# Hybrid block: three mixers, routed 32-expert layer and gated token embeddings

A Trainium2 kernel in Tile, and a series of changes to it. Each change is traced through the code, then its result is given.

The kernel normalizes and projects 1024 tokens in eight tiles of 128, runs its mixers and the output projection with its residual, and routes each token to experts. Fp32 operands are split into high and low fp16 parts, and `mm3` adds three products of them in PSUM. In the last phase a loop of 31 steps and the code after it walk the 32 experts, whose results go to `ys`, while `PLAN` slots in the steps of `Gate` tiles 0 to 4: gather, add, normalize, gate, scale by `fg`, and send to `out`. Under `tc.manual_schedule(engines=FOUR)` the four compute queues follow the order of the code. Apart from pairs of TensorE instructions, tracked tile accesses order each dependent pair through semaphore waits, except the pairs named in `tc.declare_no_dep`.

## The inputs

The reference program's inputs, by name, type and shape:

~~~text
x: float32 [1, 1024, 1024]
p: float32 [1, 1, 1024, 256]
norm1_g: float32 [1, 1024]
w_in: float32 [1, 1024, 3208]
conv_w: float32 [1, 4, 768]
conv_b: float32 [1, 768]
igate_b: float32 [1, 4]
fgate_b: float32 [1, 4]
mnorm_g: float32 [1, 384]
sb_out_g: float32 [1, 384]
sgu_ln_g: float32 [1, 256]
sgu_ln_b: float32 [1, 256]
sgu_w: float32 [1, 4, 128, 128]
sgu_b: float32 [1, 4, 128]
sgu_out_g: float32 [1, 256]
w_out: float32 [1, 1024, 1024]
norm2_g: float32 [1, 1024]
router_gw: float32 [1, 1024, 4]
router_gb: float32 [1, 4]
router_ew: float32 [1, 1024, 32]
router_eb: float32 [1, 32]
w_gate: float32 [1, 32, 1024, 256]
w_up: float32 [1, 32, 1024, 256]
w_down: float32 [1, 32, 256, 1024]
ple_norm_g: float32 [1, 1024]
ple_gate_w: float32 [1, 1024, 1024]
ple_proj_w: float32 [1, 256, 1024]
final_g: float32 [1024]
~~~

## The kernel

This version passes the check below. Parts that the changes do not touch are left out, as marked.

~~~python
import math
from contextlib import ExitStack
import concourse.bass as bass
import concourse.tile as tile
from concourse import mybir
from concourse.bass import ds
from concourse.masks import make_identity
from concourse._compat import with_exitstack
F32 = mybir.dt.float32
F16 = mybir.dt.float16
I32 = mybir.dt.int32
AF = mybir.ActivationFunctionType
OP = mybir.AluOpType
AX = mybir.AxisListType
PSUM = bass.MemoryType.PSUM
DRAM = bass.MemoryType.DRAM
P = 128
S = 1024
D = 1024
NT = S // P
KT = D // P
EPS = 1e-6
SW = 64.0
ISW = 1.0 / SW
HA = 6
DA = 64
WA = HA * DA
HM = 4
DM = 96
WM = HM * DM
WU = 256
NG = 4
CQA, CKA, CVA = 0, 384, 768
CQB, CKB, CVB, COB = 1152, 1536, 1920, 2304
CUC = 2696
NE = 32
EPG = 8
DE = 256
CAP = 128
BIG = 1 << 20
ZCLAMP = 40.0
NB = WM + 8
NWS2 = 5
NWS3 = 4
EARLY = 8
NX = 3
HS = 16.0
CUT = 320
NDW = 2
NYO = 2
GW = {6: (0,), 7: (1,), 8: (2,), 9: (3,), 10: (4,)}
GLAG = 1
TAIL = 4
RANK = 2
SETS = (9, 30)
TILES = ((10, 13), (14, 17), (17, 20), (21, 24), (25, 28))
AFTER = (8, 12, 14, 19, 23, 28, 30)
from collections import defaultdict
_p = defaultdict(list)
def add(k, *ops): _p[k] += ops
for t, (L, C) in enumerate(TILES):
    add((L, "turned"), ("load", t))
    add((L + 1, "late"), ("add", t))
    add((L + 2, "mid"), ("rms", t))
    add((L + 2, "late"), ("norm", t))
    add((L + 2, "mid"), ("embed", t))
    add((C, "up"), ("turned", t))
    for i in range(2):
        add((C + i, "mm"), ("mm", t, i))
        add((C + i, "emb"), ("emb", t, i))
        add((C + i, "gate"), ("gate", t, i), ("square", t, i), ("gained", t, 512 * i, 512 * i + 512))
    add((C + 2, "mid"), ("out", t))
    add((C + 2, "gate"), ("send", t))
add((30, "turned"), ("load", 5))
PLAN = dict(_p)
KEEP = lambda e: min(8, max(0, e - 4))
HALVES = {3: (0,), 4: (1,), 5: (2,), 6: (3,), 7: (4, 5), 8: (6, 7)}
FOUR = {mybir.EngineType.PE, mybir.EngineType.Activation, mybir.EngineType.DVE, mybir.EngineType.Pool}
@with_exitstack
def hybrid_kernel(ctx, tc, x, p, norm1_g, w_in, conv_w, conv_b, igate_b, fgate_b, mnorm_g, sb_out_g,
                  sgu_ln_g, sgu_ln_b, sgu_w, sgu_b, sgu_out_g, w_out, norm2_g,
                  router_gw, router_gb, router_ew, router_eb, w_gate, w_up, w_down,
                  ple_norm_g, ple_gate_w, ple_proj_w, final_g, out, dbg=None, stop=99):
    nc = tc.nc
    dbg = dbg or {}
    def pool(c, name, bufs=1, side="left", space=None):
        kw = {"space": space} if space is not None else {"side": side, "reuse_waits": "tile"}
        return c.enter_context(tc.tile_pool(name=name, bufs=bufs, **kw))
    const = pool(ctx, "const")
# ... lines 90 to 92 left out
    jk = const.tile([P, D], F16, name="jk")
    turn = {}
    def bank(which, name, dt=F32, n=512):
        i = turn.get(which, 0)
        turn[which] = i + 1
        b = which[i % len(which)]
        return ps.tile([P, n], dt, tag="b" + b, name=name)
    def tap(name, view, src):
        if name in dbg:
            nc.sync.dma_start(view(dbg[name]), src)
    def rows(src, n):
        return bass.AP(tensor=src.tensor, offset=src.offset, ap=[[0, P], [1, n]])
    def rsq(ms, n, cnt, name, tag):
        a = small.tile([P, n], F32, name=name + "a", tag=tag + "a")
        nc.vector.tensor_scalar(a, ms, 1.0 / cnt, EPS, op0=OP.mult, op1=OP.add)
        r = small.tile([P, n], F32, name=name + "r", tag=tag + "r")
        nc.gpsimd.tensor_tensor(r, a, nhalf[:, :n], op=OP.pow)
        return r
    def rnorm(src, n, name, tag):
        ms = small.tile([P, 1], F32, name=name, tag=tag + "m")
        nc.scalar.activation(jk[:, :n], src, AF.Square, accum_out=ms)
        return rsq(ms, 1, n, name, tag)
    def split(hi, lo, src, scale):
        nc.scalar.activation(hi, src, AF.Copy, scale=scale)
        nc.vector.scalar_tensor_tensor(lo, src, scale, hi, op0=OP.mult, op1=OP.subtract)
    def mm3(o, a, w, first, last):
        nc.tensor.matmul(o, a[0], w[0], start=first, stop=False)
        nc.tensor.matmul(o, a[0], w[1], start=False, stop=False)
        nc.tensor.matmul(o, a[1], w[0], start=False, stop=last)
    nc.scalar.preload_act_table_set("natural_log_exp_and_others")
    nhalf = const.tile([P, 8], F32, name="nhalf")
    nc.vector.memset(nhalf, -0.5)
    ident = const.tile([P, P], F32, name="ident")
    make_identity(nc, ident)
    identh = const.tile([P, P], F16, name="identh")
    nc.vector.tensor_copy(identh, ident)
    negm = const.tile([P, P], F16, name="negm")
    nc.vector.memset(negm, 0.0)
    nc.gpsimd.affine_select(negm, negm, pattern=[[-1, P]], compare_op=OP.is_gt, fill=-60000.0,
                            base=0, channel_multiplier=1)
    wc = const.tile([P, 2 * P], F32, name="wc")
    COLS = wc[:, P:].rearrange("p (n t h) -> p n t h", n=4, h=HM)
# ... lines 135 to 138 left out
    tri = const.tile([P, P], F16, name="tri")
    nc.vector.memset(tri, 1.0)
    nc.gpsimd.affine_select(tri, tri, pattern=[[1, P]], compare_op=OP.is_gt, fill=0.0,
                            base=0, channel_multiplier=-1)
    ones = const.tile([P, P], F16, name="ones")
    nc.vector.memset(ones, 1.0)
    one1 = const.tile([P, 1], F32, name="one1")
    nc.vector.memset(one1, 1.0)
    gv = const.tile([P, 2, 64], F32, name="gv")
    gates = gv[:, 0].rearrange("p (q t h) -> p q t h", q=2, h=HM)
    vec = gv[:, 1]
    zqk = dram.tile([2 * WM, S], F32, name="zqk")
    zvb = dram.tile([S, HM * (DM + 1)], F32, name="zvb")
    zob = dram.tile([S, WM], F32, name="zob")
    zyc = dram.tile([S, WU], F32, name="zyc")
    mxd = dram.tile([NT * HM, P], F32, name="mxd")
    dcd = dram.tile([NT * HM, 1], F32, name="dcd")
    hn2s = dram.tile([S, 2 * D], F16, name="hn2s")
    h2s = dram.tile([S, D], F32, name="h2s")
    perm = dram.tile([S, 4], I32, name="perm")
    tab = dram.tile([S * NE, 4], I32, name="tab")
    ys = dram.tile([2 * S, D], F32, name="ys")
    arena = pool(ctx, "arena").tile([P, 36 * S], F16, name="arena")
# ... lines 162 to 172 left out
        def __init__(self, **tags):
            self.tags, self.n = tags, dict.fromkeys(tags, 0)
        def tile(self, shape, dt, tag, name=None, bufs=None):
            offs = self.tags[tag]
            self.n[tag] += 1
            return view(offs[(self.n[tag] - 1) % len(offs)], shape, dt)
# ... lines 179 to 183 left out
    def awake(n, which="7"):
        pz = bank(which, f"awake{n}")
        for _ in range(n):
            nc.tensor.matmul(pz[:, :P], tri, ones, start=True, stop=True)
    def load_w(name, cols, tag="wst"):
        n = sum(c[1] for c in cols)
        wh = wp.tile([P, KT, NB], F16, "wh")
        wl = wp.tile([P, KT, NB], F16, "wl")
        parts = []
        def fetch():
# ... lines 194 to 196 left out
            st = wp.tile([P, 2, NB], F32, tag)
# ... lines 198 to 206 left out
    def split_w(W):
        def lo(h, l, st):
            nc.vector.scalar_tensor_tensor(l, st, SW, h, op0=OP.mult, op1=OP.subtract)
            W[3]()
# ... lines 211 to 216 left out
        lo(*W[2][-1])
    def proj(name, m, n, ops, halves=True):
        pz = bank("012", name)
        for k in range(KT):
# ... lines 221 to 225 left out
    def projT(name, W, c0, m, half):
        sl = slice(half * 512, half * 512 + 512)
        return proj(name, m, 512, lambda k: ([w[:, k, c0:c0 + m] for w in W[:2]], (hTh[:, k, sl], hTl[:, k, sl])))
    def projN(name, W, n, t, halves=True):
        sl = slice(t * P, t * P + P)
        return proj(name, P, n, lambda k: ((hTh[:, k, sl], hTl[:, k, sl]), [w[:, k, :n] for w in W[:2]]), halves)
    cR = ExitStack()
    yap = pool(ctx, "yap", 1, "right")
    ya = yap.tile([P, NT, WA], F32, name="ya")
    wop = pool(cR, "wop", 1, "right")
    woh = wop.tile([P, KT, D], F16, name="woh")
    wol = wop.tile([P, KT, D], F16, name="wol")
    gy = wop.tile([P, D], F32, name="gy")
# ... lines 239 to 246 left out
    V = vp.tile([P, NT, HA, 2, DA], F16, name="V")
    def qk_out(QK, qp, kp, half):
        QH, QL, KS = QK
        A, B = slice(0, 64), slice(64, 128)
        sl = slice(half * 512, half * 512 + 512)
        if qp is not None:
            for q, R in ((0, A), (1, B)):
                nc.scalar.activation(QH[R, q, sl], qp[R], AF.Copy, scale=ISW)
# ... lines 255 to 266 left out
    def proj_qk(j, W, QK, *halves):
        for half in halves:
            yield projT(f"pq{j}{half}", W, 0, P, half), lambda pz: qk_out(QK, pz, None, half)
            yield projT(f"pk{j}{half}", W, P, P, half), lambda pz: qk_out(QK, None, pz, half)
    def qk_tiles(j):
        if j % 2:
            return [wol[:, 2 * n:2 * n + 2] for n in range(3)]
        return [qkp.tile([P, 2, S], F16, name=f"{n}{j}", tag=n) for n in ("QH", "QL", "KS")]
    QKS = [qk_tiles(0)]
    with ExitStack() as cx:
        xp = pool(cx, "xp", 3, "right")
        g1 = xp.tile([P, D], F32, name="g1", bufs=1)
        vrow = xp.tile([64, P], F32, name="vrow", bufs=1)
        nc.vector.memset(vrow, 0.0)
        xs, rs = {}, {}
        def load(t):
            xs[t] = xp.tile([P, D], F32, name=f"x{t}", tag="x")
            nc.sync.dma_start(xs[t], x[0, t * P:(t + 1) * P, :])
        def root(t):
            rs[t] = rnorm(xs[t], D, f"r1_{t}", "n1")
        def norm(t):
            nc.vector.scalar_tensor_tensor(xs[t], xs[t], rs[t], g1, op0=OP.mult, op1=OP.mult)
# ... lines 289 to 298 left out
        def values(t):
            *_, pz = projN(f"pv{t}", WV, WA, t)
            return pz
        def values_out(t, pz):
            split(V[:, t, :, 0, :], V[:, t, :, 1, :], pz[:, :WA].rearrange("p (h d) -> p h d", d=DA), ISW)
        loads = [(vrow[16:40], conv_w[0].rearrange("j (k c) -> (j k) c", c=P)),
                 (vrow[40:46], conv_b[0].rearrange("(k c) -> k c", c=P)), (vrow[46:50], sgu_b[0]),
                 (gy[:, 0:WA], rows(sb_out_g, WA)), (gy[:, WA:WA + WM], rows(mnorm_g, WM)),
                 (gy[:, WA + WM:], rows(sgu_out_g, WU)),
                 (lgb[:, 0], rows(sgu_ln_g, WU)), (lgb[:, 1], rows(sgu_ln_b, WU))]
        def others_turned():
            pv = bank("56", "pvec")
            nc.tensor.transpose(pv[:, :64], vrow, ident[:64, :64])
            nc.vector.tensor_copy(vec, pv[:, :64])
            pt = bank("56", "psw")
# ... lines 314 to 316 left out
        sw = xp.tile([P, NG, P], F32, name="sw", bufs=1)
        load(0)
        nc.scalar.dma_start(g1, rows(norm1_g, D))
        with tc.manual_schedule(engines=FOUR):
            awake(48)
            WV = load_w("wv", [(CVA, WA)], "wst4")
# ... lines 323 to 333 left out
            for t in range(NT):
# ... lines 335 to 346 left out
                if 0 < t < 5:
                    if t == 1:
                        nc.gpsimd.dma_start(vrow[50:58], ple_norm_g[0].rearrange("(k c) -> k c", c=P))
                    for o, src in loads[2 * t - 2:2 * t]:
                        nc.gpsimd.dma_start(o, src)
# ... lines 352 to 368 left out
    fresh = []
    state = {"conv": 0, "gates": 0, "sgu": 0, "wvb": 0, "vb": 0}
    quick = []
    def advance(gens=side):
        for g in list(gens):
            if next(g, side) is side:
                gens.remove(g)
    def sgu(i):
        u, vt = uv[:, i, 0], uv[:, i, 1].rearrange("p (g d) -> p g d", g=NG)
        st = u2.tile([P, NG, 6], F32, name=f"st{i}", tag="st")
        mv = u2.tile([P, NG, 2], F32, name=f"mv{i}", tag="mv")
# ... lines 380 to 384 left out
        vn = wp.tile([P, NG, 64], F32, "vn")
# ... lines 386 to 393 left out
        for g in range(NG):
            nc.tensor.matmul(pm[:, g * 64:(g + 1) * 64], swT[:, g], vn[:, g], start=True, stop=True)
        yield
        yc = u2.tile([P, WU], F32, name=f"yc{i}", tag="yc")
# ... lines 398 to 414 left out
    def proj_uv(a, W):
        for t in range(NT):
            yield projN(f"puv{a}{t}", W, WU, t, False), lambda pz: uv_out(pz, a, t)
# ... lines 418 to 427 left out
    def ob_out(pz, t):
        zr = wp.tile([P, HM * (DM + 1)], F32, "zr")[:, :WM]
# ... lines 430 to 440 left out
    def proj_ob(W):
        for t in range(NT):
            yield projN(f"pob{t}", W, WM + 8, t), lambda pz: ob_out(pz, t)
    def vb_out(pz, t):
        zr = wp.tile([P, HM, DM + 1], F32, "zr")
# ... lines 446 to 450 left out
    def proj_vb(W):
        for t in range(NT):
            yield projN(f"pvb{t}", W, WM, t), lambda pz: vb_out(pz, t)
    cxs = {}
    def conv_out(pz, jj, half):
        if half == 0:
            cxs[jj] = ev.tile([P, S + 3], F32, name=f"cx{jj}", tag="cx")
# ... lines 458 to 463 left out
        ca = ev.tile([P, S], F32, name=f"ca{jj}", tag="ca", bufs=3)
# ... lines 465 to 470 left out
        sg = ev.tile([P, S], F32, name=f"cs{jj}", tag="ca", bufs=3)
# ... lines 472 to 484 left out
    def gate_rows():
        R = NT * HM
        gr = su.tile([R, 5, P], F32, name="gr")
        li, lf, ga, m0, nm = (gr[:, n] for n in range(5))
        e1, e2, e3 = lf, ga, m0
        gb = su.tile([R, 4], F32, name="gb")
# ... lines 491 to 493 left out
        mi = su.tile([1, 2 * R + HM], F32, name="mi")
# ... lines 495 to 541 left out
    def w_out_all():
        def fetch(k):
            st = wp.tile([P, D], F32, "wo")
            nc.sync.dma_start(st, w_out[0, k * P:(k + 1) * P, :])
            return st
# ... lines 547 to 552 left out
    class Step:
        def __init__(self, h, i):
            self.h, self.i, self.n = h, i, (i + 1) * P
        def scores(self):
            QH, QL, KS = QKS[self.h // 2]
# ... lines 558 to 569 left out
        def clamp(self):
            self.w = 512 if self.n <= 512 else S
            self.zc = at.tile([P, self.w], F32, name=f"zc{self.h}{self.i}", tag=f"zc{self.w}")
            for s0, m, pz in self.z:
                nc.vector.tensor_scalar(self.zc[:, s0:s0 + m], pz[:, :m], 0.125, ZCLAMP, op0=OP.mult, op1=OP.min)
        def softplus(self):
            self.sp = at.tile([P, self.w], F32, name=f"sp{self.h}{self.i}", tag=f"sp{self.w}", bufs=1)
            nc.scalar.activation(self.sp[:, :self.n], self.zc[:, :self.n], AF.Exp)
            nc.scalar.activation(self.sp[:, :self.n], self.sp[:, :self.n], AF.Ln, bias=one1)
# ... lines 579 to 583 left out
        def weights(self):
            nc.scalar.activation(self.zc[:, :self.n], self.zc[:, :self.n], AF.Exp)
# ... lines 586 to 594 left out
        def high(self):
            self.a = []
            for s, (m, pt) in enumerate(self.t):
                ah = at.tile([P, 512], F16, name=f"ah{self.h}{self.i}{s}", tag="ah", bufs=3)
                nc.scalar.activation(ah[:, :m * P], pt[:, :m * P], AF.Copy)
                self.a.append(ah)
        def low(self):
            for s, (m, pt) in enumerate(self.t):
                al = at.tile([P, 512], F16, name=f"al{self.h}{self.i}{s}", tag="al", bufs=3)
# ... lines 604 to 617 left out
        def norm(self):
            i = self.i
            r = rnorm(ya[:, i], WA, f"ra{i}", "na")
            yield
            nc.vector.scalar_tensor_tensor(ya[:, i], ya[:, i], r, gy[:, 0:WA], op0=OP.mult, op1=OP.mult)
            tap("y", lambda d: d[i * P:(i + 1) * P, 0:WA], ya[:, i])
    bc = lambda a, n: a.unsqueeze(2).to_broadcast([P, HM, n])
    v97 = lambda a: a[:, :HM * 97].rearrange("p (h d) -> p h d", d=97)
    class Rows:
        def __init__(self, c):
            self.c, self.sl, self.early, self.po = c, slice(c * P, c * P + P), c < 2, {}
        def tile(self, shape, tag, bufs=1):
            if self.early:
                return wp.tile(shape, F32, tag)
            return m3.tile(shape, F32, name=f"{tag}{self.c}", tag=tag, bufs=bufs)
        def bank(self, which, name):
            return bank("012" if self.early else which, name)
        def load_m(self):
            c, sl = self.c, self.sl
            self.qk = m2.tile([DM, 2 * HM, P], F32, name=f"qk{c}", tag="qk")
            nc.sync.dma_start(self.qk, zqk.rearrange("(a c) s -> c a s", c=DM)[:, :, sl])
            self.WT = m2.tile([P, HM, P], F32, name=f"WT{c}", tag="WT")
            nc.sync.dma_start(self.WT, bass.AP(tensor=mxd.tensor, offset=mxd.offset + c * HM * P,
                                               ap=[[0, P], [P, HM], [1, P]]))
            self.va = m2.tile([P, HM, DM + 1], F32, name=f"va{c}", tag="va")
            nc.sync.dma_start(self.va.rearrange("p h d -> p (h d)"), zvb[sl, :])
            self.sg = m2.tile([P, WM], F32, name=f"sg{c}", tag="sg")
            nc.sync.dma_start(self.sg, zob[sl, :])
        def load_y(self):
            self.yc = self.tile([P, WU], "ycl", 2)
            nc.sync.dma_start(self.yc, zyc[self.sl, :])
        def load_x(self):
            self.xt = o2.tile([P, D], F32, name=f"xr{self.c}", tag="xr")
            nc.sync.dma_start(self.xt, x[0, self.sl, :])
# ... lines 652 to 670 left out
        def scores(self):
# ... lines 672 to 679 left out
            self.Pm = self.tile([P, HM, P], "Pm")
            nc.vector.tensor_tensor(self.Pm, pS.rearrange("p (h t) -> p h t", t=P), self.WT, op=OP.mult)
            if c < NT - 1:
                self.kt = self.tile([P, HM * DM], "kt")
                nc.scalar.activation(self.kt, pk[:, :HM * DM], AF.Copy)
                self.vw = self.tile([P, HM, DM + 1], "vw")
                nc.gpsimd.tensor_tensor(self.vw, self.va, bc(COLS[:, 1, c], DM + 1), op=OP.mult)
        def reads(self):
# ... lines 688 to 691 left out
            nd = self.tile([P, HM, DM + 1], "nd")
# ... lines 693 to 700 left out
            dn = small.tile([P, HM], F32, name=f"dn{c}", tag="dn")
            nc.vector.scalar_tensor_tensor(dn, nd[:, :, DM], -1.0, COLS[:, 3, c], op0=OP.mult, op1=OP.max)
            nc.vector.tensor_tensor(dn, dn, nd[:, :, DM], op=OP.max)
            rd = small.tile([P, HM], F32, name=f"rd{c}", tag="rd")
            nc.vector.reciprocal(rd, dn)
            self.hh = m2.tile([P, HM, DM], F32, name=f"hh{c}", tag="hh")
            nc.vector.tensor_tensor(self.hh, nd[:, :, 0:DM], bc(rd, DM), op=OP.mult)
            tap("hb_raw", lambda d: d[self.sl, :].rearrange("q (h d) -> q h d", d=DM), self.hh)
            self.ms = small.tile([P, HM], F32, name=f"msm{c}", tag="ms4")
            for h in range(HM):
                nc.scalar.activation(jk[:, :DM], self.hh[:, h], AF.Square, accum_out=self.ms[:, h:h + 1])
        def state(self):
            c = self.c
            if c == NT - 1:
# ... lines 715 to 725 left out
        def scale(self):
            self.rm = rsq(self.ms, HM, DM, f"rm{self.c}", "nm")
            self.yb = self.hh.rearrange("p h d -> p (h d)")
            nc.vector.tensor_tensor(self.yb, self.yb, self.sg, op=OP.mult)
        def gated(self):
            nc.vector.tensor_tensor(self.hh, self.hh, bc(self.rm, DM), op=OP.mult)
            hf = self.yb
            tap("y", lambda d: d[self.sl, WA:WA + WM], hf)
        def turned(self):
            t = self.c
            self.yT = o2.tile([P, 2, KT, P], F16, name=f"yT{t}", tag="yT")
# ... lines 737 to 751 left out
        def residual(self, nh):
            t = self.c
            if nh == 0:
                self.h2 = o3.tile([P, D], F32, name=f"h2{t}", tag="h2")
            ns = slice(nh * 512, nh * 512 + 512)
            nc.vector.scalar_tensor_tensor(self.h2[:, ns], self.po[nh], ISW, self.xt[:, ns], op0=OP.mult, op1=OP.add)
            if nh:
# ... lines 759 to 761 left out
                self.ss = small.tile([P, 1], F32, name=f"ro{t}", tag="nom")
# ... lines 763 to 765 left out
        def root(self):
            self.r = rsq(self.ss, 1, D, f"ro{self.c}", "no")
        def normed(self):
            t = self.c
            nc.vector.scalar_tensor_tensor(self.xt, self.h2, self.r, g2, op0=OP.mult, op1=OP.mult)
            self.hl = o2.tile([P, 2, D], F16, name=f"hl{t}", tag="hl")
# ... lines 772 to 778 left out
        def hidden(self):
            t = self.c
            self.hT = o2.tile([P, 2, KT, P], F16, name=f"h2T{t}", tag="h2T", bufs=1)
# ... lines 782 to 793 left out
        def route(self):
            t = self.c
            ls = small.tile([P, 36], F32, name=f"ls{t}", tag="ls")
            nc.vector.tensor_reduce(ls, self.pr.rearrange("p a n -> p n a"), axis=AX.X, op=OP.add)
            lt = small.tile([P, 36], F32, name=f"lt{t}", tag="lt")
            nc.vector.scalar_tensor_tensor(lt, ls, ISW, rb, op0=OP.mult, op1=OP.add)
            tap("lg", lambda d: d[self.sl, :], lt)
            sm = self.sm = lambda n, name, dt=F32: small.tile([P, n], dt, name=f"{name}{t}", tag=name)
# ... lines 802 to 864 left out
        def count(self, o):
            for e in range(2):
                nc.tensor.matmul(o[:, e:e + 1], marked[:, self.c % 2, e], tok[:, self.c:self.c + 1], start=True, stop=True)
        def placed(self, which="4"):
            self.slots(which)
            self.send()
# ... lines 871 to 883 left out
    def projections():
# ... lines 885 to 892 left out
        W = load_w(*jobs[0][:2])
# ... lines 894 to 896 left out
        def run(groups, first, name):
            for g, (mms, then) in enumerate(groups):
                for pz in mms:
                    if pz is not None:
                        fresh.append(then(pz))
                    yield
                if g == first:
                    sp.append(split_w(nxt))
                    side.append(sp[0])
            for g in sp:
                for _ in g:
                    pass
                state[name] = 1
            sp.clear()
        for n, job in enumerate(jobs):
# ... lines 912 to 916 left out
            W = nxt
    KMAP = (0, 1, 2, 6, 3, 4, 5, 7)
    T = [Rows(c) for c in range(NT)]
    with tc.manual_schedule(engines=FOUR):
        todo = projections()
        NJ, NS, NSLOT = 88, HA * NT, 56
        steps = [Step(h, i) for h in range(HA) for i in (0, 7, 1, 6, 2, 5, 3, 4)]
        done = 0
        def stage(s, *fns):
            if 0 <= s < NS:
                for f in fns:
                    getattr(steps[s], f)()
        m2, wo = None, w_out_all()
        for s in range(NSLOT + 2):
            if state["sgu"] and state["wvb"]:
                if wo is not None:
                    side.append(wo)
                    wo = None
            if m2 is None and state["conv"] == 6 and state["gates"] and state["vb"] > 1:
                cU.close()
                cL.close()
                cM = ExitStack()
                m2 = pool(cM, "m2", 2)
                for t in range(2):
                    T[t].load_m()
                    T[t].load_y()
                DC = m2.tile([DM, NT, HM], F32, name="DC", bufs=1)
                Cst = m2.tile([DM, HM, DM + 1], F32, name="Cst", bufs=1)
                nc.sync.dma_start(DC, bass.AP(tensor=dcd.tensor, offset=dcd.offset, ap=[[0, DM], [1, HM * NT]])
                                  .rearrange("p (s h) -> p s h", h=HM))
                first = s
            if m2 is not None and s - first in (1, 3):
                side.append(T[(s - first) // 2].chunk())
            for g in fresh:
                if next(g, side) is not side:
                    side.append(g)
            fresh.clear()
# ... lines 954 to 962 left out
            want = min(NJ, NJ * (s + 1) // NSLOT)
            if done < want:
                next(todo)
                done += 1
            stage(s - 6, "values")
            while done < want:
                next(todo)
                done += 1
            stage(s - 4, "turned")
            stage(s, "scores")
            advance(quick)
        while side:
            advance()
    cA.close()
    for t in T:
# ... lines 978 to 985 left out
    g2 = lo.tile([P, D], F32, name="g2")
    wr = lo.tile([P, KT, 2, 36], F16, name="wr")
    rb = lo.tile([P, 36], F32, name="rb")
# ... lines 989 to 1004 left out
    def clear(a):
        nc.sync.dma_start(ys.rearrange("(a q) (b n) -> a q b n", q=P, b=2)[a], zero.unsqueeze(1).to_broadcast([P, 2, 512]))
    wi = lo.tile([P, 4], F32, name="wi")
    nc.gpsimd.iota(wi, pattern=[[-1, 4]], base=4, channel_multiplier=0, allow_small_or_imprecise_dtypes=True)
    ei = lo.tile([P, NE], F32, name="ei")
    nc.gpsimd.iota(ei, pattern=[[1, NE]], base=0, channel_multiplier=0, allow_small_or_imprecise_dtypes=True)
    vals = const.tile([P, NT, 2, 4], I32, name="vals")
    for k in range(2):
# ... lines 1013 to 1018 left out
    places = lo.tile([P, P], F16, name="places")
    nc.gpsimd.iota(places, pattern=[[1, P]], base=-S, channel_multiplier=0, allow_small_or_imprecise_dtypes=True)
    marked = lo.tile([P, 2, 2, P], F16, name="marked")
    seen = lo.tile([P, 2], F32, name="seen")
    nc.vector.memset(seen, 0.0)
    tok = lo.tile([P, NT], F16, name="tok")
    nc.gpsimd.iota(tok, pattern=[[P, NT]], base=0, channel_multiplier=1, allow_small_or_imprecise_dtypes=True)
    head = const.tile([P, 2], I32, name="head")
    Macc = const.tile([P, NE], F16, name="Macc")
    nc.vector.memset(Macc, 0.0)
    LE = gv.bitcast(F16).rearrange("p a (t e) -> p (a t) e", e=NE)
    sc = []
    ysc = []
    class Expert:
        def __init__(self, e, w, g, wx=None, tb=None, xg=None):
            self.e, self.w, self.g, self.wx, self.tb, self.xg = e, w, g, wx, tb, xg
            self.st, self.slot, self.xT = [None] * 3, [None] * 3, None
            self.ids = head[:, e:e + 1] if e in (0, 1) else None
        def fetch(self, slot, a, q=nc.sync):
            self.slot[a] = slot
            self.st[a] = slot.rearrange("p (k n) -> p k n", k=KT if a < 2 else 2)
            q.dma_start(self.st[a], self.w[a].rearrange("(k q) n -> q k n", q=P))
        def free(self, a, now=True):
            if now:
                ready.append(self.slot[a])
        def split_g(self, a, half=None):
            if a == 0 and not half:
                self.gw = [self.g.tile([P, KT, 2 * DE], F16, name=f"g{p_}{self.e}", tag=f"g{p_}") for p_ in "hl"]
            cs = slice(a * DE, (a + 1) * DE)
            ks = slice(0, KT) if half is None else slice(half * 4, half * 4 + 4)
            split(self.gw[0][:, ks, cs], self.gw[1][:, ks, cs], self.st[a][:, ks], SW)
            self.free(a, half != 0)
        def split_d(self):
# ... lines 1052 to 1055 left out
            else:
                self.dw = [self.wx.tile([P, 2, D], F16, name=f"d{p_}{self.e}", tag=f"d{p_}", bufs=NDW) for p_ in "hl"]
            split(self.dw[0], self.dw[1], self.st[2], SW)
            self.free(2)
        def gather(self):
            if self.ids is None:
                self.ids = self.tb[:, 0:1]
            nc.gpsimd.indirect_dma_start(
# ... lines 1064 to 1066 left out
        def room(self):
            return self.wx.tile([P, 2, KT, P], F16, name=f"xT{self.e}", tag="xT", bufs=1)
        def turned(self):
            self.xT = self.xT or self.room()
            for a in range(2):
                pt = bank("01", f"xt{self.e}{a}", F16, 1024)
# ... lines 1073 to 1082 left out
        def act(self):
            self.hm = wc
            nc.scalar.activation(wc, self.pg[:, :DE], AF.Silu, scale=ISW)
            nc.vector.scalar_tensor_tensor(wc, self.pg[:, DE:], ISW, wc, op0=OP.mult, op1=OP.mult)
        def hidden(self):
# ... lines 1088 to 1090 left out
            self.hT = self.wx.tile([P, 2, 2, P], F16, name=f"hT{self.e}", tag="hT", bufs=1)
# ... lines 1092 to 1101 left out
        def scaled(self):
            self.yo = self.wx.tile([P, D], F32, name=f"yo{self.e}", tag="yo", bufs=1 if self.e == "o" else NYO)
            for nh, pd in enumerate(self.pd):
                nc.scalar.activation(self.yo[:, nh * 512:nh * 512 + 512], pd, AF.Copy, scale=self.tb.bitcast(F32)[:, 2:3])
# ... lines 1106 to 1113 left out
        def run(self):
            def part(src, n):
                st = self.wx.tile([P, D], F32, name="wst", tag="wst")
                nc.sync.dma_start(st.rearrange("p (k n) -> p k n", n=n), src.rearrange("(k q) n -> q k n", q=P))
                w = [self.wx.tile([P, D], F16, name=f"w{p_}o", tag=f"w{p_}") for p_ in "hl"]
                split(w[0], w[1], st, SW)
                return [v.rearrange("p (k n) -> p k n", n=n) for v in w]
            self.gather()
            self.turned()
            self.pg = bank("23", "pgo")
            for a in range(2):
                o = self.pg[:, a * DE:(a + 1) * DE]
                for k in range(KT):
                    if k % 4 == 0:
                        w = part(self.w[a][k * P:(k + 4) * P, :], DE)
                    mm3(o, (self.xT[:, 0, k], self.xT[:, 1, k]), (w[0][:, k % 4], w[1][:, k % 4]), k == 0, k == KT - 1)
            self.act()
            self.hidden()
            self.pd = [bank("56", f"pdo{nh}") for nh in range(2)]
            for k in range(2):
                w = part(self.w[2][k * P:(k + 1) * P, :], D)
                for nh in range(2):
                    ns = slice(nh * 512, nh * 512 + 512)
                    mm3(self.pd[nh], (self.hT[:, 0, k], self.hT[:, 1, k]), (w[0][:, 0, ns], w[1][:, 0, ns]), k == 0, k == 1)
            self.scaled()
            self.scatter()
    E = [Expert(e, (w_gate[0, e], w_up[0, e], w_down[0, e]), gpool) for e in range(NE)]
    yaf = ya.rearrange("p t n -> p (t n)")
    class GateW:
        def __init__(self):
            self.st, self.slot = [None] * 5, [None] * 5
# ... lines 1145 to 1149 left out
        def split(self, a, hi, lo):
            if a < 4:
                for k in range(2):
                    split(hi[:, k], lo[:, k], self.st[a][:, k], g3[:, 2 * a + k:2 * a + k + 1])
            else:
                split(hi, lo, self.st[a], SW)
            ready.append(self.slot[a])
# ... lines 1157 to 1164 left out
    def feed(n, q=nc.sync):
        for _ in range(n):
            e, a = parts.pop(0)
            E[e].fetch(ready.pop(0), a, q)
    feed(len(ready))
    def at_(c, f, *a):
        if 0 <= c < NT:
            getattr(T[c], f)(*a)
    with tc.manual_schedule(engines=FOUR):
# ... lines 1174 to 1241 left out
        cR.close()
        fg = yaf[:, 0:D]
        ws3 = pool(ctx, "ws3")
        kept, spare = [], [ws3.tile([P, 2 * D], F32, name=f"ws3{i}") for i in range(3)]
        if NWS3 > 3:
            spare.append(pool(ctx, "ws4").tile([P, 2 * D], F32, name="ws4"))
        ws2 = pool(ctx, "ws2", 1, "right")
        xgp = pool(ctx, "xgp", 1, "right")
        tabs = xgp.tile([P, NE, 4], I32, name="tabs")
        cnt = xgp.tile([1, 2, NE], F32, name="cnt")
        most = xgp.tile([1, 2], I32, name="most")
        mxi, mxc = most[:, 0:1], most.bitcast(F32)[:, 1:2]
        cnti = xgp.tile([1, NE], I32, name="cnti")
        done = xgp.tile([P, NE + 1], F32, name="done")
        order = xgp.tile([P, NT, 4], I32, name="order")
        def counts():
            pcn = bank("2", "pcn")[:, :2 * NE]
            nc.tensor.matmul(pcn[:, :NE], ones, Macc, start=True, stop=True)
            for t in range(NT):
                nc.tensor.matmul(pcn[:, NE:], ones, LE[:, t], start=(t == 0), stop=(t == NT - 1))
            nc.vector.tensor_copy(cnt[:, 0], pcn[0:1, :NE])
            nc.vector.scalar_tensor_tensor(cnt[:, 1], pcn[0:1, NE:], float(-S), cnt[:, 1], op0=OP.mult, op1=OP.add)
            nc.vector.tensor_reduce(mxc, cnt, axis=AX.XY, op=OP.max)
            nc.vector.tensor_copy(mxi, mxc)
            nc.vector.tensor_copy(cnti, cnt[:, 0])
            nc.vector.tensor_copy(done[:, 1:], pcn[:, NE:])
            nc.gpsimd.dma_start(tabs, tab[0:P * NE].rearrange("(q e) c -> q e c", e=NE))
        xgs = [xgp.tile([P, 2, KT, P], F16, name=f"xg{i}") for i in range(NX - 1)]
        xgs.append(yaf[:, 2 * D:].bitcast(F16).rearrange("p (a k n) -> p a k n", a=2, k=KT))
        assert NX == 3
        spare[3:3] = [ws2.tile([P, 2 * D], F32, name=f"ws2{i}") for i in range(NWS2)][::-1]
# ... lines 1273 to 1278 left out
        nc.gpsimd.memset(cnt, 0.0)
        nc.gpsimd.memset(done[:, 0:1], 0.0)
        for t in range(NT - 1):
            nc.gpsimd.memset(cnt[:, 1, AFTER[t]:AFTER[t] + 1], float(S * P * (t + 1)))
# ... lines 1283 to 1288 left out
    def at_e(e, f, *a):
        if 0 <= e < NE:
            getattr(E[e], f)(*a)
    over = nc.values_load(mxi, min_val=0, max_val=S * S)
    with tc.If(over > CAP):
        with tc.tile_pool(name="ovc", bufs=1, side="right") as ovc:
            xo = ovc.tile([P, 2, KT, P], F16, name="xTo")
            late = ovc.tile([1, 1], F32, name="late")
            nc.vector.tensor_reduce(late, cnt[:, 1], axis=AX.X, op=OP.max)
            lateh = ovc.tile([1, 1], F16, name="lateh")
            nc.vector.tensor_scalar(lateh, late, 0.0, 2.0 * S, op0=OP.is_gt, op1=OP.mult)
            least = ovc.tile([1, S // CAP], I32, name="least")
            nc.gpsimd.iota(least, pattern=[[CAP, S // CAP]], base=0, channel_multiplier=0)
            nc.vector.tensor_scalar(least[:, 0:1], late, 0.0, float(S), op0=OP.is_le, op1=OP.mult)
            with tc.For_i(0, NE) as e:
                with tc.For_i(0, S // CAP) as b:
                    n_e = nc.values_load(cnti[:, ds(e, 1)], min_val=0, max_val=S)
                    n_b = nc.values_load(least[:, ds(b, 1)], min_val=0, max_val=S)
                    with tc.If(n_e > n_b):
                        sq = lambda w: w[0, ds(e, 1)].rearrange("o k n -> (o k) n")
                        more = Expert("o", (sq(w_gate), sq(w_up), sq(w_down)), ovc, ovc, None, xgs[-1])
                        more.xT = xo
                        more.tb = ovc.tile([P, 4], I32, name="tbo")
                        nc.gpsimd.dma_start(more.tb, tab.rearrange("(b q e) c -> b q e c", q=CAP, e=NE)
                                            [ds(b, 1), :, ds(e, 1), :].rearrange("b q e c -> q (b e c)"))
                        more.run()
            pl = bank("4", "late")[:, :1]
            nc.tensor.matmul(pl, ones[0:1, :], lateh, start=True, stop=True)
            gone = ovc.tile([P, 1], F32, name="gone")
            nc.vector.tensor_copy(gone, pl)
            nc.vector.tensor_scalar(tabs[:, :, 1], tabs[:, :, 1], gone, None, op0=OP.add)
    wx = pool(ctx, "wx", 2, "right")
    for e in range(NE):
        E[e].tb, E[e].xg, E[e].wx = tabs[:, e], xgs[e % NX], wx
    def refill(e):
        while retired[0] < KEEP(e) and ready:
# ... lines 1325 to 1328 left out
    def slot():
        return (kept or ready).pop(0)
    def ranks():
        R.s = yaf[:, :2 * D]
# ... lines 1333 to 1339 left out
    def ranked():
        pk = bank("7", "rank")[:, :NT * NE]
        nc.tensor.matmul(pk, tri, R.own.rearrange("p t e -> p (t e)"), start=True, stop=False)
        nc.tensor.matmul(pk, ones, R.acc.rearrange("p t e -> p (t e)"), start=False, stop=True)
        w = R.s[:, D:D + NT * NE].rearrange("p (t e) -> p t e", e=NE)
        nc.vector.tensor_tensor(w, pk.rearrange("p (t e) -> p t e", e=NE),
                                done[:, :NE].unsqueeze(1).to_broadcast([P, NT, NE]), op=OP.add)
        nc.vector.tensor_tensor(w, w, R.own, op=OP.mult)
        R.at = R.s[:, D + NT * NE:D + NT * NE + NT]
# ... lines 1349 to 1361 left out
    W = E[NE]
    def gate_w(a):
        if a % 2 == 0:
            pg_.append([slot().bitcast(F16).rearrange("p (k n) -> p k n", k=4) for _ in "hl"])
        W.split(a, *(w[:, a % 2 * 2:a % 2 * 2 + 2] for w in pg_[a // 2]))
    def proj_w():
        pw.append(slot().bitcast(F16).rearrange("p (a k n) -> p a k n", a=2, k=2))
        W.split(4, pw[0][:, 0], pw[0][:, 1])
    pg_, pw, sets = [], [], []
    def new_set():
        a, b, c = (slot() for _ in range(3))
        sets.append(((a[:, :D], a[:, D:]), b, c[:, :D].bitcast(F16).rearrange("p (a k t) -> p a k t", a=2, k=KT),
                     c[:, D:D + 512], c[:, D + 512:D + 768], c[:, D + 768:].bitcast(F16).rearrange("p (a k t) -> p a k t", a=2, k=2)))
    outs = []
    class Gate:
        def __init__(self, t):
            self.pgs = {}
            self.t, self.eng = t, nc.vector if t > NT - TAIL else nc.gpsimd
        def rows(self, out, src):
            return nc.gpsimd.indirect_dma_start(out=out, out_offset=None, in_=src,
                                         in_offset=bass.IndirectOffsetOnAxis(ap=order[:, self.t, 0:1], axis=0),
                                         bounds_check=S - 1, oob_is_err=False)
        def load(self, *a):
            self.load_h(*a)
            self.load_y()
        def load_h(self, s=0, n=None):
            h, self.y0, self.hT, self.gt, self.pin, self.pT = sets[s]
            self.h3 = h[self.t % 2 if n is None else n]
            self.rows(self.h3, h2s)
            self.rows(self.pin, p[0, 0])
        def load_y(self):
            assert len(ysc) > (AFTER + (NE - 1,))[self.t]
            y_ = self.rows(self.y0, ys.rearrange("(s k) n -> s (k n)", k=2))
            for e, s_ in enumerate(ysc):
                if e > (AFTER + (NE,))[self.t]:
                    tc.declare_no_dep(y_.ins, s_.ins, reason="rows of other tokens, or the same again")
            seen_by.append((self.t, y_))
        def add(self):
            for a in range(2):
                self.eng.tensor_tensor(self.h3, self.h3, self.y0[:, a * D:(a + 1) * D], op=OP.add)
        def rms(self):
            ms = small.tile([P, 1], F32, name=f"ms{self.t}", tag="ms")
            nc.scalar.activation(jk, self.h3, AF.Square, accum_out=ms)
            self.r = rsq(ms, 1, D, f"rg{self.t}", "n3")
        def norm(self):
            self.hn = self.y0[:, :D]
            nc.vector.tensor_scalar(self.hn, self.h3, self.r, None, op0=OP.mult)
        def embed(self, which="7"):
            pt = bank(which, f"ptr{self.t}")[:, :2 * P]
            for k in range(2):
                nc.tensor.transpose(pt[:, k * P:(k + 1) * P], self.pin[:, k * P:(k + 1) * P], ident)
            split(self.pT[:, 0], self.pT[:, 1], pt.rearrange("p (k t) -> p k t", k=2), 1.0)
        def turned(self, which="74"):
            for k0 in range(0, KT, 4):
                pt = bank(which[k0 // 4], f"h3t{self.t}{k0}")
                for k in range(4):
                    nc.tensor.transpose(pt[:, k * P:(k + 1) * P], self.hn[:, (k0 + k) * P:(k0 + k + 1) * P], ident)
                split(self.hT[:, 0, k0:k0 + 4], self.hT[:, 1, k0:k0 + 4], pt.rearrange("p (k t) -> p k t", t=P), HS)
        def mm(self, nh, which="7", cuts=(0, 512)):
# ... lines 1421 to 1426 left out
        def emb(self, nh, which="4"):
            ns = slice(nh * 512, nh * 512 + 512)
            self.pd = bank(which, f"ppd{self.t}{nh}")
            for k in range(2):
                mm3(self.pd, (self.pT[:, 0, k], self.pT[:, 1, k]), (pw[0][:, 0, k, ns], pw[0][:, 1, k, ns]), k == 0, k == 1)
        def gate(self, nh, a=0, b=512):
            cs, ns = slice(a, b), slice(nh * 512 + a, nh * 512 + b)
            nc.scalar.activation(self.gt[:, cs], self.pgs[nh, a][:, :b - a], AF.Tanh, scale=0.5 * ISW / HS)
            nc.vector.scalar_tensor_tensor(self.gt[:, cs], self.gt[:, cs], 1.0, self.pd[:, cs], op0=OP.add, op1=OP.mult)
            nc.vector.scalar_tensor_tensor(self.h3[:, ns], self.gt[:, cs], 0.5 * ISW, self.h3[:, ns], op0=OP.mult, op1=OP.add)
        def square(self, nh, a=0, b=512):
            if nh == 0:
                self.sq = small.tile([P, 2], F32, name=f"sq{self.t}", tag="sq")
            nc.scalar.activation(jk[:, :b - a], self.h3[:, nh * 512 + a:nh * 512 + b], AF.Square, accum_out=self.sq[:, nh:nh + 1])
        def summed(self):
            self.ms = small.tile([P, 1], F32, name=f"ms{self.t}", tag="ms")
            nc.vector.tensor_scalar(self.ms, self.sq[:, 0:1], 1.0 / D, EPS, op0=OP.mult, op1=OP.add)
        def more(self):
            nc.vector.scalar_tensor_tensor(self.ms, self.sq[:, 1:2], 1.0 / D, self.ms, op0=OP.mult, op1=OP.add)
        def gained(self, a, b, eng=None):
            (eng or self.eng).tensor_tensor(self.h3[:, a:b], self.h3[:, a:b], fg[:, a:b], op=OP.mult)
        def last(self):
            self.r = small.tile([P, 1], F32, name="rl", tag="n4r")
            nc.gpsimd.tensor_tensor(self.r, self.ms, nhalf[:, :1], op=OP.pow)
            nc.vector.tensor_scalar(self.h3[:, 384:], self.h3[:, 384:], self.r, None, op0=OP.mult)
            nc.scalar.activation(self.h3[:, :384], self.h3[:, :384], AF.Copy, scale=self.r)
            self.away()
        def out(self):
            nc.vector.tensor_tensor(self.sq[:, 0:1], self.sq[:, 0:1], self.sq[:, 1:2], op=OP.add)
            self.r = rsq(self.sq[:, 0:1], 1, D, f"rf{self.t}", "n4")
        def send(self):
            if self.eng is nc.vector:
                nc.vector.scalar_tensor_tensor(self.h3, self.h3, self.r, fg, op0=OP.mult, op1=OP.mult)
            else:
                nc.vector.tensor_scalar(self.h3, self.h3, self.r, None, op0=OP.mult)
            self.away()
        def away(self):
            s_ = nc.gpsimd.indirect_dma_start(
                out=out[0], out_offset=bass.IndirectOffsetOnAxis(ap=order[:, self.t, 0:1], axis=0), in_=self.h3, in_offset=None)
            for o in outs:
                tc.declare_no_dep(s_.ins, o.ins, reason="distinct rows")
            outs.append(s_)
    seen_by = []
    G = [Gate(t) for t in range(NT)]
    def scatter(e):
        if e >= 0:
            E[e].scatter()
            for t, y_ in seen_by:
                if e > (AFTER + (NE,))[t]:
                    tc.declare_no_dep(ysc[-1].ins, y_.ins, reason="rows of other tokens, or the same again")
    def plan(e, point):
        for f, t, *a in PLAN.pop((e, point), ()):
            getattr(G[t], f)(*a)
    with tc.manual_schedule(engines=FOUR):
# ... lines 1481 to 1484 left out
        for e in range(NE - 1):
# ... lines 1486 to 1492 left out
            if e == RANK + 6:
                nc.gpsimd.dma_start(order, perm.rearrange("(t q) c -> q t c", q=P))
                nc.gpsimd.dma_start(fg, rows(final_g, D))
            E[e].up()
            plan(e, "up")
# ... lines 1498 to 1510 left out
            if e + 2 < NE:
                E[e + 2].split_g(1)
            plan(e, "late")
            E[e].hidden()
            plan(e, "emb")
# ... lines 1516 to 1521 left out
            at_e(e - 1, "scaled")
            plan(e, "gate")
            plan(e, "end")
        a, z = NE - 2, NE - 1
# ... lines 1526 to 1545 left out
        G[5].emb(0, "7")
        G[5].gate(0)
        G[5].square(0)
        G[6].embed("0")
        G[6].add()
# ... lines 1551 to 1554 left out
        G[6].turned("01")
        G[5].gate(1)
        G[5].square(1)
        G[6].mm(0, "23")
# ... lines 1559 to 1592 left out
_INS = ['x', 'p', 'norm1_g', 'w_in', 'conv_w', 'conv_b', 'igate_b', 'fgate_b', 'mnorm_g', 'sb_out_g',
# ... lines 1594 to 1596 left out
_OUTS = [((1, 1024, 1024), 'float32')]
def kernel(**inputs):
# ... lines 1599 to 1605 left out
    for name in _INS:
        a = _np.ascontiguousarray(inputs[name])
        arrays[f"in_{name}_dram"] = a
        args.append(nc.dram_tensor(f"in_{name}_dram", a.shape, _mybir.dt.from_np(a.dtype), kind="ExternalInput").ap())
    for i, (shape, dtype) in enumerate(_OUTS):
        dt = _mybir.dt.from_np(_np.dtype(dtype))
        args.append(nc.dram_tensor(f"out_{i}_dram", shape, dt, kind="ExternalOutput").ap())
# ... lines 1613 to 1618 left out
~~~

## The check

Each version is built for the chip and then run in the instruction-level simulator with its race detector on. The run must end, and the outputs must be finite and agree with the reference within bounds. A version can fail by a data race (a PSUM bank conflict among them), a semaphore race, a deadlock, NaN or inf, wrong values, a read of memory that it has not written, or a refusal by the build. The simulator fills memory that was never written with NaN and refuses most reads of bytes that still belong to an earlier tile. Tile gives a tile its slot at its first write; tiles of one tag take their slots in the order in which the code first writes them, while other ready work may be reordered; a deadlock over slots is found when the kernel is built.

## Change 1, to the kernel above

~~~diff
--- before.py
+++ after.py
@@ -40,6 +40,7 @@
 BIG = 1 << 20
 ZCLAMP = 40.0
 NB = WM + 8
+DEBUG=0
 NWS2 = 5
 NWS3 = 4
 EARLY = 8
@@ -68,7 +69,7 @@
     for i in range(2):
         add((C + i, "mm"), ("mm", t, i))
         add((C + i, "emb"), ("emb", t, i))
-        add((C + i, "gate"), ("gate", t, i), ("square", t, i), ("gained", t, 512 * i, 512 * i + 512))
+        add((C + i, "gate"), ("gate", t, i), ("square", t, i))
     add((C + 2, "mid"), ("out", t))
     add((C + 2, "gate"), ("send", t))
 add((30, "turned"), ("load", 5))
@@ -1405,7 +1406,7 @@
             self.r = rsq(ms, 1, D, f"rg{self.t}", "n3")
         def norm(self):
             self.hn = self.y0[:, :D]
-            nc.vector.tensor_scalar(self.hn, self.h3, self.r, None, op0=OP.mult)
+            self.eng.tensor_scalar(self.hn, self.h3, self.r, None, op0=OP.mult)
         def embed(self, which="7"):
             pt = bank(which, f"ptr{self.t}")[:, :2 * P]
             for k in range(2):
@@ -1443,8 +1444,8 @@
             nc.vector.tensor_scalar(self.ms, self.sq[:, 0:1], 1.0 / D, EPS, op0=OP.mult, op1=OP.add)
         def more(self):
             nc.vector.scalar_tensor_tensor(self.ms, self.sq[:, 1:2], 1.0 / D, self.ms, op0=OP.mult, op1=OP.add)
-        def gained(self, a, b, eng=None):
-            (eng or self.eng).tensor_tensor(self.h3[:, a:b], self.h3[:, a:b], fg[:, a:b], op=OP.mult)
+        def gained(self, a, b, eng=nc.vector):
+            eng.tensor_tensor(self.h3[:, a:b], self.h3[:, a:b], fg[:, a:b], op=OP.mult)
         def last(self):
             self.r = small.tile([P, 1], F32, name="rl", tag="n4r")
             nc.gpsimd.tensor_tensor(self.r, self.ms, nhalf[:, :1], op=OP.pow)
@@ -1458,7 +1459,8 @@
             if self.eng is nc.vector:
                 nc.vector.scalar_tensor_tensor(self.h3, self.h3, self.r, fg, op0=OP.mult, op1=OP.mult)
             else:
-                nc.vector.tensor_scalar(self.h3, self.h3, self.r, None, op0=OP.mult)
+                self.eng.tensor_scalar(self.h3, self.h3, self.r, None, op0=OP.mult)
+                self.gained(0, D, self.eng)
             self.away()
         def away(self):
             s_ = nc.gpsimd.indirect_dma_start(
~~~

The change removes the planned `gained` step, multiplies by `fg` inside `send` for tiles not on `nc.vector`, moves `norm` and that `send` scaling to `self.eng`, changes `gained`'s default engine and adds `DEBUG`. Two things are to be checked: whether every row of `h3` is multiplied by `fg` exactly once before `away`, and whether the moved gpsimd instructions stay ordered with the accesses to `y0`, `h3` and `self.r` on other engines.

`self.eng` is `nc.vector if t > NT - TAIL else nc.gpsimd`. With `NT` = 8 and `TAIL` = 4, tiles 0 to 4 are on gpsimd, exactly the five in `TILES`. Their `send` at `(C + 2, "gate")` scales by `self.r`, calls `self.gained(0, D, self.eng)` over all 1024 columns, then `self.away()`. The planned halves are gone, so `fg` enters once. `square` still reads `h3` before any gain, so `self.r` is unchanged. `fg` is loaded at `e == RANK + 6`, which is 8, and the first `send` is at 15. For tiles 5 to 7 `self.eng` is `nc.vector`, which equals the new default.

`add` reads `y0` on gpsimd, `rms` reads `h3` on ScalarE and ends in a gpsimd `pow` into `self.r`, and `norm` then writes `y0[:, :D]`. These accesses are tracked, and the printed `declare_no_dep` calls name only `ys` and `out` transfers. Scale followed by gain is a dependent pair on tracked `h3`, both on gpsimd, so the gain waits for the scale. `away` waits for the gain. Each of these waits is for an instruction that stands earlier in the code, so no circle forms.

Verdict: it passes the check.

Result: the version passed the check.

## Change 2, on top of change 1

This one passes the check and is taken as given; a later change starts from it.

~~~diff
--- before.py
+++ after.py
@@ -972,6 +972,8 @@
             stage(s - 4, "turned")
             stage(s, "scores")
             advance(quick)
+            if DEBUG:
+                print(s, done, state, m2 is not None, wo is None)
         while side:
             advance()
     cA.close()
~~~

## Change 3, to the kernel above

~~~diff
--- before.py
+++ after.py
@@ -68,7 +68,7 @@
     for i in range(2):
         add((C + i, "mm"), ("mm", t, i))
         add((C + i, "emb"), ("emb", t, i))
-        add((C + i, "gate"), ("gate", t, i), ("square", t, i), ("gained", t, 512 * i, 512 * i + 512))
+        add((C + i, "gate"), ("gate", t, i), ("square", t, i))
     add((C + 2, "mid"), ("out", t))
     add((C + 2, "gate"), ("send", t))
 add((30, "turned"), ("load", 5))
~~~

The change drops the `gained` entry from the planned "gate" steps of the tiles in `TILES` and leaves `gained`, `out` and `send` as they were. Two things are to be checked: whether `h3` of each tile in `TILES` is still multiplied by `fg` before `away`, and whether the remaining `gate`, `square`, `out` and `send` accesses to `h3` stay ordered across engines.

`TILES` has five entries, so the planned steps concern tiles 0 to 4. `self.eng` is `nc.vector` only for `t > NT - TAIL`, that is `t` > 4, so all five are on gpsimd. Their `send` takes the else branch, `nc.vector.tensor_scalar(self.h3, self.h3, self.r, None, op0=OP.mult)`, and then `self.away()`. The multiplication by `fg` in `send` stands only in the other branch. The dropped entry, two calls of 512 columns each, was where these tiles met `fg`. Of what remains, `gate`, `square`, `out` and `send` finish `h3`, and on this path none of the four reads `fg`.

Order is intact. `gate` writes `h3` on VectorE, `square` reads it on ScalarE into `self.sq`, and `out` sums the two columns and forms `self.r` through a gpsimd `pow`. `send` rewrites `h3` on VectorE before the DMA reads it. All are tracked tiles with waits between engines.

So 5 × 128 = 640 of the 1024 rows leave as `h3 * r` in place of `h3 * r * fg`. Each of their columns lacks its factor from `final_g`, and the output is wrong.

Verdict: it gives wrong values.

Result: the version gave wrong values.

~~~text
output 0 (1, 1024, 1024): relative error 3.735e-02 (under 2e-2 is asked for); farthest at (0, 753, 90): 3.325486183166504 for 3.878092050552368
~~~

## Change 4, on top of change 2

~~~diff
--- before.py
+++ after.py
@@ -1408,7 +1408,7 @@
             self.r = rsq(ms, 1, D, f"rg{self.t}", "n3")
         def norm(self):
             self.hn = self.y0[:, :D]
-            self.eng.tensor_scalar(self.hn, self.h3, self.r, None, op0=OP.mult)
+            nc.vector.tensor_scalar(self.hn, self.h3, self.r, None, op0=OP.mult)
         def embed(self, which="7"):
             pt = bank(which, f"ptr{self.t}")[:, :2 * P]
             for k in range(2):
~~~

The change issues the `tensor_scalar` in `norm` on `nc.vector` for every tile instead of on `self.eng`. Two things are to be checked: whether the vector write of `hn` over `y0[:, :D]` waits for the reads of `y0` in `add` and for `self.r` from `rms`, and whether its place in the vector queue at the "late" point lets every engine's fixed order complete.

For tiles 5 to 7 `self.eng` is already `nc.vector`, so only tiles 0 to 4 move. `add` at `(L + 1, "late")` reads both halves of `y0` and writes `h3` on gpsimd. `rms` at `(L + 2, "mid")` squares `h3` on ScalarE, and `rsq` ends in a gpsimd `pow` that writes `self.r`. `norm` at `(L + 2, "late")` overwrites `y0[:, :D]` and reads `h3` and `self.r`. All three lie in tracked tiles, and neither `add`, the `pow` nor `norm` stands in a printed `declare_no_dep` pair, so the vector instruction waits for both `add` and `pow`.

In every pair of `TILES`, C is L + 3, so `turned` reads `hn` at `(C, "up")`, after `norm`. The queues follow the code, and `add` and `pow` stand before `norm` there. The `pow` waits for the vector `tensor_scalar` inside `rsq`, which is ahead of `norm` in the vector queue. Every wait that the change moves points backwards, and `norm` opens no tile, so no circle forms. The Trainium skill (SBUF page) says the port pair shared with GpSimd blocks the loser for one instruction, which costs only time.

Verdict: it passes the check.

Result: the version passed the check.
